# A change to a kernel

A Trainium2 kernel in raw Bass. Each change is traced through the code before it is run; then its result is given, and at the end why.

## The inputs

From the reference program:

~~~python
D_MODEL = 1024
BATCH = 1
SEQ = 512
DEPTH = 1
HEAD_DIM = 64
BRANCH_W = D_MODEL // 4
N_BRANCH = 4
N_HEADS = BRANCH_W // HEAD_DIM
SC_K = 3
SB_BLOCK = 128
SSM_GROUPS = 2
SSM_STATE = 64
SSM_CONV_K = 4
SSM_CHUNK = 256
SSM_CONV_DIM = BRANCH_W + 2 * SSM_GROUPS * SSM_STATE
MOBA_BLOCK = 256
MOBA_TOPK = 3
MOBA_QCHUNK = 128
SEQ_MULTIPLE = 256
FFN_HIDDEN = ((8 * D_MODEL + 3 * 256 - 1) // (3 * 256)) * 256
RMS_EPS = 1e-6
W_A_IN = 3 * BRANCH_W
W_B_IN = 3 * BRANCH_W
W_C_IN = BRANCH_W + SSM_CONV_DIM + N_HEADS
W_D_IN = 3 * BRANCH_W
W_G_IN = N_BRANCH * D_MODEL
IN_SPLITS = [W_A_IN, W_A_IN + W_B_IN, W_A_IN + W_B_IN + W_C_IN,
             W_A_IN + W_B_IN + W_C_IN + W_D_IN]
N_IN = W_A_IN + W_B_IN + W_C_IN + W_D_IN + W_G_IN
CHUNK = 64
EPS = 1e-6
ATT_HEADS = 16
ATT_KV_HEADS = 2
ATT_GROUP = ATT_HEADS // ATT_KV_HEADS
ATT_WIDTH = ATT_HEADS * HEAD_DIM
KV_WIDTH = ATT_KV_HEADS * HEAD_DIM
WINDOW = 128
WINDOW_CHUNKS = WINDOW // CHUNK
ROPE_THETA = 500000.0
def setup_inputs(seed=0):
    out = dict(first_inputs(seed))
    for name, value in second_inputs(seed + 1).items():
        if name != "x":
            out[name + "_2"] = value
    return out
def setup_inputs(seed=0):
    import zlib
    import numpy as np
    out = dict(_drawn_inputs(seed))
    spreads = {}
    factors = {'ssm_conv_b': 4.486,
     'ssm_norm_g': 6.155,
     'norm2_g': 4.616,
     'final_g': 2.75,
     'norm_g_2': 3.039,
     'b_merge_2': 24.563,
     'att_sinks_2': 64.0,
     'sg_b_2': 2.889,
     'sg_ln_g_2': 8.0,
     'sg_ln_b_2': 28.96}
    for name, (base, spread) in spreads.items():
        noise = np.random.default_rng([zlib.crc32(name.encode()), seed]).standard_normal(out[name].shape)
        drawn = base * np.exp(spread * noise) if base else spread * noise
        out[name] = __import__('jax').numpy.asarray(drawn.astype(out[name].dtype))
    for name, factor in factors.items():
        out[name] = (out[name] * factor).astype(out[name].dtype)
    return out
~~~

## The kernel

This version passes the check below. Parts that the changes do not touch are left out, as marked.

~~~python
import numpy as np
import concourse.bass as bass
from concourse import mybir
from contextlib import ExitStack
from dataclasses import dataclass
SEQ, DM = 512, 1024
P = 128
KD = DM // P
TT = SEQ // P
HEADS, DH = 4, 64
BW = HEADS * DH
FFN = 2816
# ... lines 13 to 16 left out
UC = 256
# ... lines 18 to 30 left out
for _n, _w in (("g1", 8), ("ca", 6), ("cw", 16), ("cb", 4), ("ng", 2), ("dsk", 2), ("g2", 8), ("fg", 8),
# ... lines 32 to 35 left out
NPAR = _at
# ... lines 37 to 55 left out
def build_program(nc, xt, par, cst1, cst2a, w_in, w_branch, w_o, w_gu, w_down, w_in2, sg_w, sg_b, ln_g,
# ... lines 57 to 62 left out
    with ctx:
# ... lines 64 to 67 left out
        def sem(name):
            if name not in sems:
                sems[name] = ctx.enter_context(nc.semaphore(name))
            return sems[name]
        raw = place("raw", [P, 2, 8, UC], 0)
        whi = place("whi", [P, 2, 8, UC], 16, f32r)
        wlo = place("wlo", [P, 2, 8, UC], 32, f32r)
# ... lines 75 to 77 left out
        xT = place("xT", [P, KD, SEQ], 60)
        hh = place("hh", [P, KD, SEQ], 76, f32r)
        hl = place("hl", [P, KD, SEQ], 92, f32r)
        c1 = place("c1", [P, 640], 108)
        ones_r = place("ones_r", [P, P], 110.5, f32r)
        prm = place("prm", [P, NPAR], 112)
# ... lines 84 to 176 left out
        y2h, y2l = hh, hl
# ... lines 178 to 213 left out
        ones = c1[:, 256:384]
        neg_strict = c1[:, 384:512]
        negmask = c1[:, 512:640]
        warm = place("warm", [P, P], U0)[:, :]
        def pcol(name, i, n=1):
            return prm[:, PAR[name][0] + i:PAR[name][0] + i + n]
# ... lines 220 to 233 left out
        mrl = sml[:, 144:148]
        wnm = sml[:, 148:156]
        wls = sml[:, 156:164]
        wsum = sml[:, 72:88]
        wmx = sml[:, 8:72].rearrange("p (m h e i) -> p m h e i", m=8, h=2, e=2)
        ln_sum = sml[:, 172:176]
        ln_neg = sml[:, 176:180]
        ln_sq = sml[:, 180:184]
        lrs = sml[:, 228:232]
        row_sq = sml[:, 172:180].rearrange("p (t h) -> p t h", h=2)
        row_b = sml[:, 180:184]
        row_sq2 = sml[:, 184:186]
        half_c = sml[:, 232:252]
        G = [ctx.enter_context(nc.psum_tensor(f"gemm{i}", [P, 512], f32)) for i in range(4)]
        mix01 = ctx.enter_context(nc.psum_tensor("mix01", [P, 1024], f32))
        M = [mix01[:, 0:512], mix01[:, 512:1024]] + [ctx.enter_context(nc.psum_tensor(f"mix{i}", [P, 512], f32)) for i in (2, 3)]
# ... lines 250 to 256 stand in the diff
        w_score = mix01[:, :].rearrange("p (h e c) -> p h e c", h=2, e=2)
        def w_min(v):
            return wnm[:, 4 * (v % 2):4 * (v % 2) + 4].rearrange("p (h e) -> p h e", h=2)
        def w_sums(v):
            return wsum[:, 8 * (v % 2):8 * (v % 2) + 8].rearrange("p (h e i) -> p h e i", h=2, e=2)
        def w_total(v):
            return wls[:, 4 * (v % 2):4 * (v % 2) + 4].rearrange("p (h e) -> p h e", h=2)
        def w_from(s):
            return P if s % TT == 0 else 0
        def za_tile(m):
            return za[:, m % 4, :] if m < 6 else za_last[:, m - 6, :]
        def as_f32(ap):
            return ap.bitcast(f32)
        def outer(row):
            return row.rearrange("p (c q) -> p c q", q=P)[:, 0::3, :]
        def halves(bank, row):
# ... lines 273 to 286 left out
        N_A, N_VV = 12, 8
        ORDER = (0, 2, 3, 1)
        N_B = 16
        n_b0, n_c0 = N_A, N_A + N_B
# ... lines 291 to 307 left out
        def tiles_before(n):
            return 2 * n + 2 * min(max(n - n_b0, 0), N_B)
# ... lines 310 to 333 left out
        def raw_block(u, f, k):
            return raw[:, u.n % 2, k * u.kt:(k + 1) * u.kt, f * P:(f + 1) * P]
# ... lines 336 to 379 left out
        BLOCK = {L_P1: whole(blk_v[0]), L_P5: [a[:, :, :] for a in blk_a], L_P2: whole(wide(raw, R3)), L_P3: whole(wide(raw, R2)),
                 L_P7: whole(blk_v[1]), L_P6: whole(blk_q), L_P4: whole(blk_w[R3])}
        LOW = {L_P1: whole(blk_v_lo[0]), L_P5: [a[:, :, :] for a in blk_a_lo], L_P2: whole(blk_r_lo[R3]), L_P3: whole(blk_r_lo[R2]),
               L_P7: whole(blk_v_lo[1]), L_P6: whole(blk_q_lo), L_P4: whole(wide(wlo, R3))}
        HIGH = {L_P1: x_hi[0], L_P5: wide(whi, R2), L_P2: wide(wlo, R2), L_P3: wide(whi, R3), L_P7: x_hi[1], L_P6: q_hi, L_P4: x_hi[0]}
# ... lines 385 to 389 left out
        N_SEVEN = len(SEVEN)
        C_END = SEVEN[-1].c0 + sums_of(SEVEN[-1].kind)
        p1_s, p5_s = (lambda t: blk_v[0][:, t, :]), (lambda t: blk_v[0][:, 2 + t, :])
        def kept(m):
            return slice(0, HALF if m < 4 else SEQ)
        K_GROUPS = (slice(0, 2), slice(2, 4))
        def later(ks):
            return slice(4 + ks.start, 4 + ks.stop)
        def raw_count(n):
            def dmas(m):
                return 2 if N_VV <= m < N_VV + 2 or n_b0 <= m < n_c0 or n_d0 <= m <= n_e0 else 1
            return 16 * sum(dmas(m) for m in range(n % 2, n + 1, 2))
        block = ctx.enter_context(nc.Block())
        @block.sync
        def _(sp):
            def load_x(i):
                sp.dma_start(xT[:, X_PIECES[i], :], xt[:, X_PIECES[i], :]).then_inc(sem(f"x_in{i}"), 16)
            def load(n, src, dst=None):
                sp.dma_start(raw[:, n % 2] if dst is None else dst, src).then_inc(sem(f"raw_in{n % 2}"), 16)
            def slot_free(n):
                if n >= 2:
                    sp.wait_ge(sem("lo_done"), 2 * (n - 1))
# ... lines 412 to 417 stand in the diff
                first_weights(q)
                load_x(q + 1)
            for n, c in enumerate(a_cols):
                if n >= 1:
                    slot_free(n)
                    if c is None:
                        for i, cv in enumerate((IN_VD, IN_VB)):
                            load(n, cols(w_in, cv, UC, 4 * (n - N_VV), 4), raw[:, n % 2, i::2, :])
                    else:
                        load(n, cols(w_in, c, UC))
                if n == 7:
                    sp.wait_ge(sem("ya"), 2)
                    sp.wait_ge(sem("silu"), 4)
                    for half, whole in ((bmx, bm), (cmx, cm)):
                        for to in (0, 64):
                            sp.dma_start(half[to:to + 64, :], whole[64 - to:P - to, :]).then_inc(sem("bc_swapped"), 16)
                    sp.wait_ge(sem("x_turned"), 1)
# ... lines 435 to 440 left out
                if n == 1:
                    sp.dma_start(c1[:, :], cst1).then_inc(sem("c1_in"), 16)
                    sp.dma_start(wdt_in[:, :, :], cols(w_in, IN_DT, HEADS)).then_inc(sem("wdt_in"), 16)
            def stream(n0, count, sources):
                with sp.Fori(0, count // 2) as i:
                    for j in range(2):
# ... lines 447 to 450 left out
                        sp.wait_ge(sem("lo_done"), 2 * u + 2 * (n0 - 1))
                        for src, dst in parts:
                            sp.dma_start(dst, src).then_inc(sem(f"raw_in{slot}"), 16)
            def tiles_of(w, c0, k0=0, k=KD, dst=raw, at=0):
# ... lines 455 to 461 left out
            for q, br in enumerate(ORDER[:2]):
                for u in range(4):
                    n = n_b0 + 4 * q + u
# ... lines 465 to 467 left out
                    if n == n_b0 + 1:
# ... lines 469 to 471 left out
                    if n == n_b0 + 5:
# ... lines 473 to 475 left out
            for q, br in enumerate(ORDER[2:], 2):
                stream(n_b0 + 4 * q, 4, both(tiles_of(w_in, IN_G + br * DM), tiles_of(w_branch[br], 0, 0, 2, raw_b)))
            stream(n_c0, 4, both(tiles_of(w_o, 0)))
            sp.wait_ge(sem("tile_done"), tiles_before(n_c0))
            for f, (n0, part, h0) in enumerate(ffn_units):
                half = part // 2
                stream(n0, part, lambda u, slot: [(cols(w_gu, (u + h0) * P + c, P), raw[:, slot, :, at:at + P])
                                                  for c, at in ((0, 0), (FFN, P))])
                def down_from(c0):
                    return both(tiles_of(w_down, c0, h0, half), tiles_of(w_down, c0, h0 + half, part - half, raw, half))
# ... lines 486 to 506 left out
            for k in (0, 4):
                load(n_e0, cols(w_in2, I2_K, UC, k, 4), raw[:, n_e0 % 2, k:k + 4])
            sp.wait_ge(sem("tile_done"), tiles_before(n_e0))
            sp.dma_start(wT[:, :, :], sg_w).then_inc(sem("wT_in"), 16)
            def stream_pairs(n0, first, second):
                with sp.Fori(0, 4) as p:
                    for j, (w, c0) in enumerate((first, second)):
# ... lines 514 to 516 left out
                        sp.wait_ge(sem("lo_done"), 4 * p + 2 * (n0 + j - 1))
                        sp.dma_start(raw[:, slot], src).then_inc(sem(f"raw_in{slot}"), 16)
# ... lines 519 to 545 left out
            def load_wide(u):
                slot = raw[:, (n_vs + u) % 2].rearrange("p (k a) c -> p k (a c)", a=2)
# ... lines 548 to 568 left out
            stream(n_gs + 6, 2, both(tiles_of(w_so, 2 * UC)))
            for i in range(2):
                slot_free(n_o2 + i)
                load(n_o2 + i, o2_block(4, 0) if i else o2_sums[SUM_4], wide(raw, (n_o2 + i) % 2))
            sp.wait_ge(sem("tile_done"), T_END)
            sp.wait_ge(sem("wT_in"), 208)
            sp.dma_start(blk_q[:, :, :], o2_sums[SUM_2]).then_inc(sem("wT_in"), 16)
            sp.dma_start(blk_w[R3][:, :, :], o2_block(4, 1)).then_inc(sem("wT_in"), 16)
            sp.wait_ge(sem("x_stored"), 128 + 64 * KD)
            for t in (2, 0, 1, 3):
                sp.dma_start(xr[t][:, :], x2_rows[t * P:(t + 1) * P, :]).then_inc(sem("rows_in"), 16)
            sp.wait_ge(sem("y2_sum"), KD)
            sp.dma_start(fg2b[:, :], fg2_row.partition_broadcast(P)).then_inc(sem("c2_in"), 16)
            for t, h, done, count in ((2, 0, "out_dve", 1), (2, 1, "out_act", 1), (3, 0, "out_dve", 2), (3, 1, "out_act", 2),
                                      (0, 0, "row_pre", 13), (0, 1, "out_dve", 3), (1, 1, "out_dve", 4)):
                sp.wait_ge(sem(done), count)
                sp.dma_start(out[t * P:(t + 1) * P, h * 512:(h + 1) * 512], xr[t][:, h * 512:(h + 1) * 512]).then_inc(sem("o_out"), 16)
            sp.wait_ge(sem("o_out"), 256)
        @block.gpsimd
        def _(pool):
            def rest(n, s, with_b=False):
                pool.wait_ge(sem("hi_done"), n + 1)
                if with_b:
                    a = lambda t: t[:, s].rearrange("p k c -> p (k c)")
                    nc.gpsimd.tensor_tensor(a(wlo_b), a(raw_b), as_f32(a(whi_b)), ALU.subtract)
                for j in range(2):
                    for k in (0, 4):
                        a = lambda t: t[:, s, k:k + 4, j * P:(j + 1) * P]
                        last = nc.gpsimd.tensor_tensor(a(wlo), a(raw), as_f32(a(whi)), ALU.subtract)
                    last.then_inc(sem("lo_done"), 1)
            def rests(n0, n1, with_b=False):
                if (n1 - n0) // 2:
                    with pool.Fori(0, (n1 - n0) // 2) as i:
                        for s in range(2):
# ... lines 603 to 613 stand in the diff
            sub, mult = ALU.subtract, ALU.mult
            def plain_rest(u, b, f, k):
                return nc.gpsimd.tensor_tensor(part_of(wlo, u, b), raw_block(u, f, k), as_f32(part_of(whi, u, b)), sub)
            def first_rests(u):
                pool.wait_ge(sem("s_hi"), 5 * u.w + 1)
                plain_rest(u, A11, 0, 0)
                plain_rest(u, A12, 0, 1).then_inc(sem("lo_done"), 1)
            def fourth_rest(u):
                pool.wait_ge(sem("hi_done"), u.n + 1)
                pool.wait_ge(sem("s_made"), 3 * u.w + 3)
                plain_rest(u, A22, 1, 1).then_inc(sem("lo_done"), 1)
            def third_sum(u):
                pool.wait_ge(sem(f"raw_in{u.n % 2}"), raw_count(u.n))
                if u.w:
                    pool.wait_ge(sem("s3_lo"), u.w)
                nc.gpsimd.tensor_tensor(third_of(u), raw_block(u, 0, 0), raw_block(u, 1, 0), sub).then_inc(sem("s3_made"), 1)
            def third_rest(u):
                pool.wait_ge(sem("s_hi"), 5 * u.w + 4)
                nc.gpsimd.tensor_tensor(part_of(wlo, u, S3), third_of(u), as_f32(part_of(whi, u, S3)), sub)\
# ... lines 633 to 636 left out
            def seven_group(units, after):
# ... lines 638 to 644 left out
                for u, nx in zip(units, units[1:] + [None]):
# ... lines 646 to 655 left out
                    else:
                        rest(u.n + 1, (u.n + 1) % 2)
                after(units[-1])
            for f, (n0, part, h0) in enumerate(ffn_units):
                seven_group(HIDDEN[f], hidden)
                rests(n0 + part + 1, HIDDEN[f + 1][0].n if f < len(FFN_PARTS) - 1 else n_e0)
            def no_product(u):
                return
            rests(n_e0, n_ga)
            pool.wait_ge(sem("t_made"), 5)
            seven_group(SECOND, no_product)
            def block_rest(i):
                pool.wait_ge(sem("s_hi"), HIGH_AT[i])
                for k in range(4):
                    h, c = k // 2, k % 2
                    last = nc.gpsimd.tensor_tensor(LOW[i][h][:, c, :], BLOCK[i][h][:, c, :], as_f32(HIGH[i][:, k, :]), sub)
                last.then_inc(sem("s3_lo"), 1)
            rests(n_gs + 5, n_gs + 6)
            block_rest(L_P1)
            rests(n_gs + 6, N_UNITS)
# ... lines 676 to 722 left out
        def _(pe):
            mm = nc.tensor.matmul
            def gemm_fm(T, n, s, xh, xl, kts, col, first, whi_=whi, wlo_=wlo, hooks=None, ready=None):
# ... lines 726 to 729 left out
                if first:
                    pe.wait_ge(sem("hi_done"), n + 1)
# ... lines 732 to 739 left out
                if whi_ is whi:
                    pe.wait_ge(sem("lo_done"), 2 * n + 1 + col // P)
# ... lines 742 to 746 left out
            def wide_unit(n, half, T0, hook):
                s = n % 2
                for t in range(TT):
# ... lines 750 to 752 left out
                    if t == 0:
                        pe.wait_ge(sem("hi_done"), n + 1)
                    for i in range(4):
                        w = whi[:, s, 2 * i:2 * i + 2, :].rearrange("p a c -> p (a c)")
                        mm(o, hh[:, 4 * half + i, tok], w, start=(half == 0 and i == 0), stop=False)
                        mm(o, hl[:, 4 * half + i, tok], w, start=False, stop=False)
                    if t == 0:
                        pe.wait_ge(sem("lo_done"), 2 * n + 2)
                    for i in range(4):
                        w = wlo[:, s, 2 * i:2 * i + 2, :].rearrange("p a c -> p (a c)")
                        last = mm(o, hh[:, 4 * half + i, tok], w, start=False, stop=(half == 1 and i == 3))
                    if half == 1:
                        last.then_inc(sem("tile_done"), 1)
                    elif t == TT - 1:
                        last.then_inc(sem("half_done"), 1)
                    hook(t)
            def unit_fm(n, xh=hh, xl=hl, kts=KD, after=None, hooks=None, ready=None):
# ... lines 770 to 774 left out
            def unit_last_k(n, xh, xl, kts, ready, between=None, between_at=0, hooks=None):
                last_k, s = kts - 1, n % 2
                tiles = [(bank_of(tiles_before(n) + j), j * P) for j in range(2)]
                for j, (bank, col) in enumerate(tiles):
                    pe.wait_ge(sem("tile_free"), free_before(tiles_before(n) + j))
                    if j == 0:
                        pe.wait_ge(sem("hi_done"), n + 1)
                    for k in range(last_k):
                        if j == 0:
                            pe.wait_ge(sem(ready[0]), ready[1] + k + 1)
                        w = whi[:, s, k, col:col + P]
# ... lines 786 to 789 left out
                    pe.wait_ge(sem("lo_done"), 2 * n + 1 + j)
                    for k in range(last_k):
                        mm(bank[:, :], wlo[:, s, k, col:col + P], xh[:, k, :], start=False, stop=False)
                    if between and j == between_at:
                        between()
                pe.wait_ge(sem(ready[0]), ready[1] + kts)
                for bank, col in tiles:
                    w = whi[:, s, last_k, col:col + P]
                    mm(bank[:, :], w, xh[:, last_k, :], start=False, stop=False)
                    mm(bank[:, :], w, xl[:, last_k, :], start=False, stop=False)
                    mm(bank[:, :], wlo[:, s, last_k, col:col + P], xh[:, last_k, :], start=False, stop=True).then_inc(sem("tile_done"), 1)
            def first_unit():
                pe.wait_ge(sem("warm"), 1)
                for i in range(WARM):
                    mm(G[0][:, 0:P], warm, warm, start=True, stop=True)
                def products(w, x, k, start=False, stop=False):
                    for j in range(2):
                        last = mm(G[j][:, :], w[:, 0, k, j * P:(j + 1) * P], x[:, k, :], start=start, stop=stop)
                        if stop:
                            last.then_inc(sem("tile_done"), 1)
# ... lines 810 to 827 stand in the diff
                pe.wait_ge(sem("sq_sum"), KD)
                mm(M[0][:, :], ones_r[:, :], x_sqh[:, :], start=True, stop=False)
                mm(M[0][:, :], ones_r[:, :], x_sql[:, :], start=False, stop=True).then_inc(sem("r_ps"), 1)
            def st_dt():
                pe.wait_ge(sem("wdt"), 1)
                for k in range(KD):
                    o = M[0][32 * (k % 4):32 * (k % 4) + 32, :]
                    last = mm(o, wdt[:, k, :], xT[:, k, :], start=(k < 4), stop=(k >= 4), tile_position=(0, 32 * (k % 4)))
                last.then_inc(sem("dt_ps"), 1)
            def st_dtT():
                pe.wait_ge(sem("dt_f"), 1)
                for t in range(TT):
                    last = nc.tensor.transpose(M[0][:, t * P:(t + 1) * P], dtf[:, t * P:(t + 1) * P], ident)
                last.then_inc(sem("dt_ps"), 1)
            def st_acs():
                pe.wait_ge(sem("adt"), 1)
                mm(M[3][:, 0:TT * HEADS], u_incl, adt, start=True, stop=False)
                pe.wait_ge(sem("adt"), 2)
                mm(M[3][:, HEADS:TT * HEADS], ones, adt_past, start=False, stop=True).then_inc(sem("acs_ps"), 1)
# ... lines 847 to 875 left out
            def st_mn(g):
                if g:
                    pe.wait_ge(sem("yrstd"), g)
                else:
                    pe.wait_ge(sem("warm"), 2)
                pe.wait_ge(sem("ysq_lo"), g + 1)
                mm(M[1][:, :], ones_r[:, :], msqh[:, g, :], start=True, stop=False)
                mm(M[1][:, :], ones_r[:, :], msql[:, g, :], start=False, stop=True).then_inc(sem("ysum_ps"), 1)
# ... lines 884 to 949 left out
            for n in range(N_A):
# ... lines 951 to 954 left out
                elif n == 0:
                    first_unit()
                elif n == 1:
                    gemm_fm(2, 1, 1, hh, hl, KD, 0, True)
                    gemm_fm(3, 1, 1, hh, hl, KD, P, False, hooks={4: sum_squares})
                else:
                    unit_fm(n, after=after)
            for i in range(N_B):
                n = n_b0 + i
                s = n % 2
                yhi, ylo = ((yh[0], yl[0]), (yh[1], yl[1]), (ydh, ydl), (yh[0], yl[0]))[i // 4]
                for j in range(2):
                    T = tiles_before(n) + 2 * j
                    gemm_fm(T, n, s, hh, hl, KD, j * P, j == 0)
# ... lines 969 to 975 left out
            def seven_products(u, x, ready):
# ... lines 977 to 979 left out
                def product(o, b, xi, lo_ready=None):
                    if b in ready:
                        pe.wait_ge(sem(ready[b][0]), ready[b][1])
                    for k in range(u.kt):
                        wk = part_of(whi, u, b)[:, k, :]
                        mm(o, wk, x(xi, k)[0], start=(k == 0), stop=False)
                        mm(o, wk, x(xi, k)[1], start=False, stop=False)
                    if lo_ready:
                        pe.wait_ge(sem("lo_done"), lo_ready)
                    for k in range(u.kt):
                        last = mm(o, part_of(wlo, u, b)[:, k, :], x(xi, k)[0], start=False, stop=(k == u.kt - 1))
# ... lines 991 to 1006 left out
                pe.wait_ge(sem("hi_done"), n + 1)
# ... lines 1008 to 1017 left out
            def normed(xi, k):
                if xi < 3:
                    kt, tok = ((k, slice(0, HALF)), (k + 4, slice(0, HALF)), (k + 4, slice(HALF, SEQ)))[xi]
                    return hh[:, kt, tok], hl[:, kt, tok]
                return t_hi[:, xi - 3, k, :], t_lo[xi - 3][:, k, :]
            for f, (n0, part, h0) in enumerate(ffn_units):
                if f == 0:
                    def sum_rows():
                        pe.wait_ge(sem("warm"), 2)
                        pe.wait_ge(sem("acc0_lo"), 2)
                        mm(M[0][:, :], ones_r[:, :], acc0h[:, :], start=True, stop=False)
                        mm(M[0][:, :], ones_r[:, :], acc0l[:, :], start=False, stop=True).then_inc(sem("norm_ps"), 1)
                    unit_last_k(n0, hh, hl, KD, ("h_lo", KD), sum_rows)
# ... lines 1031 to 1037 left out
            def sum_both():
                pe.wait_ge(sem("acc0_lo"), 6)
                for i in range(2):
                    mm(M[i][:, :], ones_r[:, :], acc12h[i][:, :], start=True, stop=False)
                    last = mm(M[i][:, :], ones_r[:, :], acc12l[i][:, :], start=False, stop=True)
                last.then_inc(sem("norm_ps"), 1)
            unit_last_k(n_e0, hh, hl, KD, ("h_lo", 2 * KD))
# ... lines 1045 to 1105 left out
            for p in range(4):
                n = n_qz + 2 * p
                for u in range(2):
                    for j in range(2):
                        gemm_fm(tiles_before(n + u) + j, n + u, (n + u) % 2, hh, hl, KD, j * P, j == 0,
# ... lines 1111 to 1119 left out
            def normed_2(xi, k):
                if xi < 3:
                    kt, tok = ((k, slice(0, HALF)), (k + 4, slice(0, HALF)), (k + 4, slice(HALF, SEQ)))[xi]
                    return hh[:, kt, tok], hl[:, kt, tok]
                if xi == 6:
                    return hh[:, k, HALF:], hl[:, k, HALF:]
# ... lines 1126 to 1173 left out
            last_product(L_P1, B1, hh[:, 0:4, left], hl[:, 0:4, left])
# ... lines 1175 to 1178 left out
            last_product(L_P2, B3, hh[:, 4:8, left], hl[:, 4:8, left])
            last_product(L_P3, B4, hh[:, 4:8, right], hl[:, 4:8, right])
# ... lines 1181 to 1185 left out
            last_product(L_P4, B3, hh[:, 0:4, right], hl[:, 0:4, right], tiles=1)
            pe.wait_ge(sem("c_sum"), C_END + 4)
            last_tile(L_P4, (B3[1], B4[1]), hh[:, 0:4, right], hl[:, 0:4, right])
        @block.scalar
        def _(act):
            fn = nc.scalar.activation
            def split(n, i=0):
# ... lines 1193 to 1195 left out
                if n in FIRST_HALF:
                    act.wait_ge(sem("half_done"), FIRST_HALF.index(n) + 1)
                elif n >= 2:
                    act.wait_ge(sem("tile_done"), 4 * i + tiles_before(n - 1))
                s = n % 2
                a = lambda t: t[:, s].rearrange("p k c -> p (k c)")
                if n_b0 <= n < n_c0:
                    fn(a(whi_b), a(raw_b), ACT.Copy)
                fn(a(whi), a(raw), ACT.Copy).then_inc(sem("hi_done"), 1)
            links = [0]
            def link(ins):
                links[0] += 1
                ins.then_inc(sem("act_link"), 1)
                act.wait_ge(sem("act_link"), links[0])
            def rsqrt(dst, mean_of, n):
                link(fn(dst, mean_of, ACT.Ln, scale=1.0 / n, bias=pcol("eps", 0)))
# ... lines 1212 to 1218 stand in the diff
            for m in range(KD):
                for i, piece in enumerate(X_PIECES):
                    if piece.start == m:
                        act.wait_ge(sem(f"x_in{i}"), 16)
                fn(hh[:, m, :], xT[:, m, :], ACT.Copy, scale=pcol("g1", m)).then_inc(sem("h_hi"), 1)
                q = (m + 1) // 2
                if m % 2 and q < 4:
                    act.wait_ge(sem(FIRST_IN[q]), 16)
                    if q == 1:
                        act.wait_ge(sem("first_hi"), 1)
                    fn(whi[:, 0, 2 * q:2 * q + 2], raw[:, 0, 2 * q:2 * q + 2], ACT.Copy).then_inc(sem("first_hi" if q < 3 else "hi_done"), 1)
            def squares(ms):
                for m in ms:
                    if m >= 5:
                        act.wait_ge(sem("sq_sum"), m - 4)
                    fn(M[m % 4][:, :] if m else x_sq[:, :], xT[:, m, :], ACT.Square).then_inc(sem("x_sq"), 1)
# ... lines 1235 to 1242 left out
            fn(ealog, pcol("alog", 0, 4), ACT.Exp).then_inc(sem("R"), 1)
# ... lines 1244 to 1346 left out
            for i in range(N_B):
                n = n_b0 + i
# ... lines 1349 to 1359 left out
            for p in range(4):
                for j in range(2):
# ... lines 1362 to 1367 left out
                    fn(hh[:, m, :], xT[:, m, :], ACT.Copy, scale=pcol("g2", m)).then_inc(sem("h_hi"), 1)
                    fn(SQ0[m % 2][:, :], xT[:, m, :], ACT.Square).then_inc(sem("sq12"), 1)
                    fn(hn[:, m, :], xT[:, m, :], ACT.Copy, scale=pcol("g2", m)).then_inc(sem("hn"), 1)
# ... lines 1371 to 1378 left out
            def first_his(u):
# ... lines 1380 to 1384 left out
                for b in ((A11, A12) if u.kt < 4 else (None,)):
                    if b is None:
                        last = fn(blocks(whi, u.base, A11, 2), raw[:, u.n % 2, :, 0:P], ACT.Copy)
                    else:
                        last = fn(part_of(whi, u, b), raw_block(u, 0, b), ACT.Copy)
                last.then_inc(sem("s_hi"), 1)
            def fourth_hi(u):
                if not u.first:
                    act.wait_ge(sem("part_ps"), 5 * u.w - 1)
                fn(part_of(whi, u, A22), raw_block(u, 1, 1), ACT.Copy).then_inc(sem("hi_done"), 1)
            def sum_hi(u, b):
# ... lines 1396 to 1400 left out
                elif b == S2:
# ... lines 1402 to 1407 left out
                elif b == S3:
# ... lines 1409 to 1415 left out
                fn(part_of(whi, u, b), src, ACT.Copy).then_inc(sem("s_hi"), 1)
# ... lines 1417 to 1422 left out
            def split_after(u):
# ... lines 1424 to 1426 left out
                fn(whi[:, n % 2], raw[:, n % 2], ACT.Copy).then_inc(sem("hi_done"), 1)
# ... lines 1428 to 1463 left out
            for f, (n0, part, h0) in enumerate(ffn_units):
# ... lines 1465 to 1486 left out
                for m in range(KD):
# ... lines 1488 to 1491 left out
                    fn(hh[:, m, :], xT[:, m, :], ACT.Copy, scale=fgng[:, m:m + 1]).then_inc(sem("h_hi"), 1)
                    if m % 2 and m < KD - 1:
                        split(n + 2)
                    fn(SQ1[m % 2][:, :], xT[:, m, :], ACT.Square)
                    fn(SQ2[m % 2][:, :], xT[:, m, :], ACT.Square, scale=pcol("fg", m)).then_inc(sem("sq12"), 1)
# ... lines 1497 to 1499 left out
            link(fn(r1[:, :], M[0][:, :], ACT.Ln, scale=1.0 / DM, bias=pcol("eps", 0)))
# ... lines 1501 to 1512 left out
            def w_exp(v):
# ... lines 1514 to 1522 left out
                for h in range(2):
                    last = fn(w_sums(v)[:, h, :, 1], w_min(v)[:, h, :], ACT.Exp, bias=pcol("sink", 2 * (v // 2) + h))
# ... lines 1525 to 1594 left out
            for high, src in zip(quadrants(hh), quadrants(hn2)):
# ... lines 1596 to 1606 left out
            def second_act(u):
                kind, p = second_of(u)
                for j in range(2):
# ... lines 1610 to 1612 left out
                    elif kind == "z":
                        fn(zb[:, j, :], zb[:, j, :], ACT.Silu).then_inc(sem("zs_act"), 1)
                    else:
                        g = tiles2(out_of(u))[:, j, :]
                        fn(g, g, ACT.Sigmoid, bias=pcol("bm", (8 if kind == "g" else 0) + 2 * p + j)).then_inc(sem("gm_act"), 1)
# ... lines 1618 to 1724 left out
        def _(dve):
            v = nc.vector
            tt, ts, stt = v.tensor_tensor, v.tensor_scalar, v.scalar_tensor_tensor
# ... lines 1728 to 1732 left out
            def tile_ready(T):
                dve.wait_ge(sem("tile_done"), T + 1)
            def scaled(T, dst, scale=None):
                tile_ready(T)
                if scale is None:
                    ins = tt(dst, bank_of(T)[:, :], R[:, :], ALU.mult)
                else:
                    ins = stt(out=dst, in0=bank_of(T)[:, :], scalar=scale, in1=R[:, :], op0=ALU.mult, op1=ALU.mult)
                ins.then_inc(sem("tile_free"), 1)
                dve.wait_ge(sem("tile_free"), T + 1)
            def scaled_tm(T, dsts, w):
                tile_ready(T)
                for i, (t, dst) in enumerate(dsts):
                    last = ts(dst, G[T % 4][:, i * w:(i + 1) * w], rcol[:, t:t + 1], None, ALU.mult)
                last.then_inc(sem("tile_free"), 1)
            v.memset(warm, 0.0).then_inc(sem("warm"), 1)
# ... lines 1749 to 1764 stand in the diff
            tt(fgng, pcol("fg", 0, 8), pcol("ng2", 0, 8), ALU.mult)
            v.memset(cbuf[:, :, 0:2], 0.0)
            link(v.memset(xbuf[:, :, 0:3], 0.0))
            link(v.memset(wdt[:, :, :], 0.0))
            dve.wait_ge(sem("wdt_in"), 16)
            tt(wdt[:, :, 0:HEADS], wdt_in[:, :, :], pcol("g1", 0, KD).unsqueeze(2).broadcast_to((P, KD, HEADS)), ALU.mult)\
                .then_inc(sem("wdt"), 1)
            def conv_a(f):
                link(tt(cbuf[:, f, 2:], cbuf[:, f, 2:], xa[:, f, :], ALU.mult))
                link(ts(xa[:, f, :], cbuf[:, f, 0:SEQ], pcol("ca", f), None, ALU.mult))
                for k in (1, 2):
                    link(stt(out=xa[:, f, :], in0=cbuf[:, f, k:k + SEQ], scalar=pcol("ca", 2 * k + f), in1=xa[:, f, :],
                             op0=ALU.mult, op1=ALU.add))
                tt(xa[:, f, :], xa[:, f, :], bgate[:, f, :], ALU.mult).then_inc(sem("ya"), 1)
            def silu_out(i, dst, val):
                dve.wait_ge(sem("sig"), i + 1)
                stt(out=dst, in0=etmp[:, :], scalar=1.0, in1=val, op0=ALU.add, op1=ALU.mult).then_inc(sem("silu"), 1)
            conv_dst = [xs[:, 0, :], xs[:, 1, :], bm[:, :], cm[:, :]]
            def conv_c(f):
                d = conv_dst[f]
                link(ts(d, xbuf[:, f, 0:SEQ], half_c[:, f:f + 1], half_c[:, 16 + f:17 + f], ALU.mult, ALU.add))
                for k in (1, 2, 3):
                    last = stt(out=d, in0=xbuf[:, f, k:k + SEQ], scalar=half_c[:, 4 * k + f:4 * k + f + 1], in1=d, op0=ALU.mult, op1=ALU.add)
# ... lines 1788 to 1793 left out
            def st_dtT():
# ... lines 1795 to 1797 left out
                tt(by_head, by_head, pcol("dtb", 0, 4).unsqueeze(1).broadcast_to((P, TT, HEADS)), ALU.add).then_inc(sem("dt_f"), 1)
# ... lines 1799 to 1807 left out
                for d in (15, 13, 11, 9, 7, 5, 3):
                    link(stt(out=dtq, in0=dtq, scalar=1.0 / d, in1=dts2, op0=ALU.add, op1=ALU.mult))
                link(stt(out=dtq, in0=dtq, scalar=1.0, in1=dts, op0=ALU.add, op1=ALU.mult))
                link(ts(dtv, dtv, 0.0, None, ALU.max))
                link(stt(out=dtv, in0=dtq, scalar=2.0, in1=dtv, op0=ALU.mult, op1=ALU.add))
                dve.wait_ge(sem("R"), 2)
                stt(out=adt.rearrange("p (t h) -> p t h", h=HEADS), in0=dtv.rearrange("p (t h) -> p t h", h=HEADS), scalar=-1.0,
# ... lines 1815 to 1851 left out
            def st_mh2(h):
# ... lines 1853 to 1855 left out
                for part, acc in halves(M[0], xs[r, f, :]):
                    last = stt(out=part, in0=part, scalar=prm[r, PAR["dsk"][0] + f:PAR["dsk"][0] + f + 1], in1=acc, op0=ALU.mult, op1=ALU.add)
# ... lines 1858 to 1862 left out
            def st_ml(g):
                dve.wait_ge(sem("y_sq"), 2 * g + 2)
                tt(msql[:, g, :], msq[:, g, :], as_f32(msqh[:, g, :]), ALU.subtract).then_inc(sem("ysq_lo"), 1)
            def st_mn(g):
                dve.wait_ge(sem("yrstd"), g + 1)
                stt(out=sz[:, g, :], in0=sz[:, g, :], scalar=pcol("ng", g), in1=mrs[:, g, :], op0=ALU.mult, op1=ALU.mult)\
                    .then_inc(sem("yn"), 1)
                dve.wait_ge(sem("yc_hi"), g + 1)
                tt(yl[1][:, g, :], sz[:, g, :], as_f32(yh[1][:, g, :]), ALU.subtract).then_inc(sem("yc_lo"), 1)
# ... lines 1872 to 1891 left out
            def out_lo(hi_name, dst_h, dst_l, name, h):
                f, r = h // 2, head_rows(h)
                dve.wait_ge(sem(hi_name), h + 1)
                his = halves(M[3], as_f32(dst_h[r, f, :]))
# ... lines 1896 to 1931 left out
            for n in range(N_A):
                for j in range(2):
# ... lines 1934 to 1936 left out
                    elif n == 1:
# ... lines 1938 to 1942 left out
                    elif n == 2:
                        scaled(T, cbuf[:, j, 2:])
                        if j == 1:
                            for f in range(2):
                                conv_a(f)
                            for f in range(2):
                                dve.wait_ge(sem("ya_hi"), f + 1)
                                tt(yl[0][:, f, :], xa[:, f, :], as_f32(yh[0][:, f, :]), ALU.subtract).then_inc(sem("ya_lo"), 1)
                    elif n in (3, 4):
# ... lines 1952 to 1954 left out
                    elif n == 5:
                        scaled(T, sz[:, j, :], 0.5)
                    elif n in (6, 10):
                        scaled(T, (qd if n == 6 else qb)[:, j, :], DH ** -0.5)
                    elif n in (7, 11):
                        scaled(T, (kd if n == 7 else kb)[:, j, :])
                    elif n == N_VV + 1:
# ... lines 1962 to 1972 left out
            for i in range(N_B):
                n, br = n_b0 + i, i // 4
                for j in range(2):
                    t, T = 2 * i + j, tiles_before(n_b0 + i) + 2 * j
# ... lines 1977 to 1981 left out
                    if br == 0:
                        stt(out=merged[:, m, :], in0=g, scalar=1.0, in1=G[(T + 1) % 4][:, :], op0=ALU.add, op1=ALU.mult)\
                            .then_inc(sem("tile_free"), 1)
                    else:
                        stt(out=g, in0=g, scalar=1.0, in1=G[(T + 1) % 4][:, :], op0=ALU.add, op1=ALU.mult)\
# ... lines 1987 to 1989 left out
                        if br == 3:
                            last.then_inc(sem("m_sum"), 1)
                            for mm_ in ([m - 1] if m else []) + ([m] if m == KD - 1 else []):
                                dve.wait_ge(sem("m_hi"), mm_ + 1)
                                stt(out=ml[:, mm_, :], in0=merged[:, mm_, :], scalar=0.5, in1=as_f32(mh[:, mm_, :]),
# ... lines 1995 to 2004 left out
            def add_residual(T, m):
                tile_ready(T)
                tt(xT[:, m, :], xT[:, m, :], G[T % 4][:, :], ALU.add).then_inc(sem("tile_free"), 1)
            for m in range(KD):
                add_residual(tiles_before(n_c0) + m, m)
                dve.wait_ge(sem("h_hi"), KD + m + 1)
                stt(out=hl[:, m, :], in0=xT[:, m, :], scalar=pcol("g2", m), in1=as_f32(hh[:, m, :]),
                    op0=ALU.mult, op1=ALU.subtract).then_inc(sem("h_lo"), 1)
# ... lines 2013 to 2020 left out
            tt(acc0l[:, :], acc0[:, :], as_f32(acc0h[:, :]), ALU.subtract).then_inc(sem("acc0_lo"), 1)
# ... lines 2022 to 2027 left out
            def t_rest(i):
                dve.wait_ge(sem("t_hi"), (1, 2, 4, 3)[i])
                tt(t_lo[i][:, :, :], t_sum[i][:, :, :], as_f32(t_hi[:, i]), ALU.subtract).then_inc(sem("t_lo"), 1)
# ... lines 2031 to 2033 left out
            def add_down(T, m):
                tile_ready(T)
                link(tt(G[T % 4][:, :], G[T % 4][:, :], R[:, :], ALU.mult))
                tt(xT[:, m, :], xT[:, m, :], G[T % 4][:, :], ALU.add).then_inc(sem("tile_free"), 1)
# ... lines 2038 to 2046 left out
            def first_hidden_lo(n, h):
                dve.wait_ge(sem("act_hi"), h + 1)
                tt(al[:, h, :], fu_t[:, n % 2, :], as_f32(ah[:, h, :]), ALU.subtract).then_inc(sem("act_lo"), 1)
# ... lines 2050 to 2057 left out
            def sum_rest(u, b):
                hi = {S1: 2, S2: 3, S4: 5}[b]
                dve.wait_ge(sem("s_hi"), 5 * u.w + hi)
                tt(part_of(wlo, u, b), sum_view(u, b), as_f32(part_of(whi, u, b)), ALU.subtract).then_inc(sem("s_lo"), 1)
# ... lines 2062 to 2064 left out
            def hidden_lo(u):
                h = hidden_of(u)
                dve.wait_ge(sem("act_hi"), h + 1)
                tt(al[:, h - ffn_h0(u), :], up_of(u), as_f32(ah[:, h - ffn_h0(u), :]), ALU.subtract).then_inc(sem("act_lo"), 1)
# ... lines 2069 to 2118 left out
            for f, (n0, part, h0) in enumerate(ffn_units):
# ... lines 2120 to 2157 left out
                for m in range(KD):
# ... lines 2159 to 2161 left out
                    dve.wait_ge(sem("h_hi"), 2 * KD + m + 1)
                    stt(out=hl[:, m, :], in0=xT[:, m, :], scalar=fgng[:, m:m + 1], in1=as_f32(hh[:, m, :]),
                        op0=ALU.mult, op1=ALU.subtract).then_inc(sem("h_lo"), 1)
# ... lines 2165 to 2171 left out
            for i, acc in enumerate((acc1, acc2)):
                dve.wait_ge(sem("acc0_lo"), 3 + i)
                tt(acc12l[i][:, :], acc[:, :], as_f32(acc12h[i][:, :]), ALU.subtract).then_inc(sem("acc0_lo"), 1)
# ... lines 2175 to 2187 left out
            stt(out=key_s[:, :], in0=G[T % 4][:, :], scalar=DH ** -0.5, in1=cs2[:, 1, :], op0=ALU.mult, op1=ALU.mult)\
                .then_inc(sem("key_s"), 1)
            for kv in range(2):
                for half in range(2):
                    r = slice(64 * kv, 64 * kv + 64)
                    last = stt(out=k2[64 * half:64 * half + 64, kv, :], in0=G[T % 4][r, :], scalar=DH ** -0.5, in1=cs2[r, 0, :],
# ... lines 2194 to 2200 left out
            def attention_consts():
                v.memset(w_score[0:64, :, :, 192:256], NEG)
                v.memset(w_score[64:P, :, :, 0:64], NEG)
                for e in range(2):
                    last = ts(wmx[:, :, :, e, 1], pcol("sink", 0, 16).rearrange("p (m h) -> p m h", h=2), -1.0, None, ALU.mult)
# ... lines 2206 to 2238 left out
            def w_rest(m):
                dve.wait_ge(sem("at_hi"), m + 1)
                tt(atl[:, m, :], att_t[:, :], as_f32(ath[:, m, :]), ALU.subtract).then_inc(sem("at_lo"), 1)
# ... lines 2242 to 2256 left out
            def gate_attention(p):
                for m in (2 * p, 2 * p + 1):
                    dve.wait_ge(sem("za_e"), m + 1)
                    stt(out=za_tile(m), in0=za_e[:, m % 2, :], scalar=1.0, in1=za_tile(m), op0=ALU.add, op1=ALU.mult)\
                        .then_inc(sem("za"), 1)
                dve.wait_ge(sem("za"), 2 * p + 2)
            for p in range(4):
# ... lines 2264 to 2280 left out
                def turn_x(m):
# ... lines 2282 to 2284 left out
                    v.transpose(x_turned[m % 4][:, :], xT[:, m, :]).then_inc(sem("x_turned"), 1)
                def scale_x(j):
                    m = 2 * p + j
                    stt(out=xT[:, m, :], in0=xT[:, m, :], scalar=pcol("fg", m), in1=r1[:, :], op0=ALU.mult, op1=ALU.mult)\
# ... lines 2289 to 2340 left out
            def layer_norm_first(t):
                dve.wait_ge(sem("ln_rs"), 1)
                link(stt(out=vg[:, t, :], in0=vg[:, t, :], scalar=ln_neg[:, t:t + 1], in1=lng[:, :], op0=ALU.add, op1=ALU.mult))
            def layer_norm_second(t):
                stt(out=vg[:, t, :], in0=vg[:, t, :], scalar=lrs[:, t:t + 1], in1=lnb[:, :], op0=ALU.mult, op1=ALU.add)\
                    .then_inc(sem("vb_ready"), 1)
            def normed_input():
                for k in range(KD):
                    if k == 4:
                        layer_norm_means()
                    last = stt(out=hn2[:, k, :], in0=xT[:, k, :], scalar=pcol("ng2", k), in1=r2[:, :], op0=ALU.mult, op1=ALU.mult)
# ... lines 2352 to 2359 left out
            def input_rests():
                for i in range(3):
                    dve.wait_ge(sem("t_hi"), i + 5)
                    tt(u_lo[:, i], u_sum[:, i], as_f32(u_hi[:, i]), ALU.subtract).then_inc(sem("t_lo"), 1)
            def split_rest(i):
                dve.wait_ge(sem("t_hi"), i + 8)
                tt(quadrants(hl)[i], quadrants(hn2)[i], as_f32(quadrants(hh)[i]), ALU.subtract).then_inc(sem("t_lo"), 1)
# ... lines 2367 to 2402 left out
            def mixed_rests(p):
                for m in (2 * p, 2 * p + 1):
                    dve.wait_ge(sem("sg_hi"), m + 1)
                    tt(sgl[:, m, :], sgt[:, m % 2, :], as_f32(sgh[:, m, :]), ALU.subtract).then_inc(sem("sg_lo"), 1)
            def mixed_before(u):
# ... lines 2408 to 2410 left out
                elif kind == "u":
# ... lines 2412 to 2414 left out
                elif kind == "g" and p == 0:
                    mixed_rests(3)
            def mixed_after(u):
# ... lines 2418 to 2420 left out
                elif kind == "z":
# ... lines 2422 to 2429 left out
            def gated_rest(m):
                dve.wait_ge(sem("y2_hi"), m + 1)
                tt(y2l[:, m, kept(m)], y2[:, m, kept(m)], as_f32(y2h[:, m, kept(m)]), ALU.subtract).then_inc(sem("y2_lo"), 1)
# ... lines 2433 to 2438 left out
            def late_rests(g):
                ks = K_GROUPS[g]
                dve.wait_ge(sem("t_hi"), 16 + 3 * g)
                for i in (1, 2):
                    tt(o_lo[i][:, ks], o_sum[i][:, ks], as_f32(u_hi[:, i, ks]), ALU.subtract).then_inc(sem("t_lo"), 1)
                tt(y2l[:, ks, HALF:], y2[:, ks, HALF:], as_f32(y2h[:, ks, HALF:]), ALU.subtract).then_inc(sem("t_lo"), 1)
            def block_rest(i):
                dve.wait_ge(sem("s_hi"), HIGH_AT[i])
                for h in range(2):
                    last = tt(LOW[i][h], BLOCK[i][h], as_f32(HIGH[i][:, 2 * h:2 * h + 2, :]), ALU.subtract)
# ... lines 2449 to 2453 left out
            def first_rest(g):
                ks = slice(2 * g, 2 * g + 2)
                dve.wait_ge(sem("t_hi"), 12 + g)
                tt(o_lo[0][:, ks], o_sum[0][:, ks], as_f32(u_hi[:, 0, ks]), ALU.subtract).then_inc(sem("t_lo"), 1)
            seven_group(SECOND, lambda u: None, mixed_before, (), mixed_after)
            for g in range(2):
                gated_tile(2 * g)
                gated_rest(2 * g)
                if g:
                    first_rest(0)
# ... lines 2464 to 2468 left out
            first_rest(1)
# ... lines 2470 to 2490 left out
            def row_out(t, h, root):
                dve.wait_ge(sem("R2"), root)
                o = half_of(t, h)
                stt(out=o, in0=o, scalar=rcol[:, t:t + 1], in1=fg2b[:, h * 512:(h + 1) * 512], op0=ALU.mult, op1=ALU.mult)\
# ... lines 2495 to 2522 left out
            stt(out=row_b[:, 1:2], in0=row_sq2[:, 0:1], scalar=1.0 / DM, in1=row_b[:, 1:2], op0=ALU.mult, op1=ALU.add)\
# ... lines 2524 to 2526 left out
def constants():
    i = np.arange(P)
    f = np.float32
    cst1 = np.concatenate([np.eye(P, dtype=f), (i[:, None] <= i[None, :]).astype(f), np.ones((P, P), f),
# ... lines 2531 to 2535 left out
    cos, sin = np.ones((64, SEQ), f), np.zeros((64, SEQ), f)
# ... lines 2537 to 2540 left out
def kernel(x, norm1_g, w_in, conv_a_w, ssm_conv_w, ssm_conv_b, ssm_dt_bias, ssm_a_log, ssm_d, ssm_norm_g, w_branch,
# ... lines 2542 to 2547 left out
    par = np.ascontiguousarray(np.concatenate([
# ... lines 2549 to 2554 left out
    arrays = {
        "xt": a(x)[0].T.reshape(KD, P, SEQ).transpose(1, 0, 2), "par": par, "cst1": cst1, "cst2a": cst2a, "w_in": a(w_in)[0], "w_branch": a(w_branch)[0],
# ... lines 2557 to 2568 left out
~~~

## The check

Each version is built for the chip and then run in the instruction-level simulator with its race detector on. The run must end, and the outputs must be finite and agree with the reference within bounds. A version can fail by a data race, a semaphore race, a deadlock, NaN or inf, wrong values, a read of memory that it has not written, or a refusal by the build. The simulator fills memory that was never written with NaN and refuses most reads of bytes that still belong to an earlier tile. The race detector takes semaphore waits and drains, with what follows from them, as order. Queue order serves between TensorE's matmuls and transposes, except in the row-tile case below; on another engine it does not order a compute instruction's write after an earlier compute instruction's read, whatever the distance. It also counts as data races, when nothing orders them, two engines on one PSUM bank and 32-partition quadrant, reads included; two matmuls from different row tiles of one tiling mode into one bank and quadrant; and two Pool instructions in which different Q7 cores both read or both write the same 16 partitions, the cores being counted from each operand's start partition. A wait on an engine's compute instruction covers its earlier compute instructions. Most reads of SBUF or PSUM bytes last written under another tensor's name are refused, padding included.

## Change 1, to the kernel above

~~~diff
--- before.py
+++ after.py
@@ -250,7 +250,7 @@
         SQ0, SQ1, SQ2 = M[0:2], M[0:2], M[2:4]
         X_PIECES = (slice(0, 1), slice(1, 2), slice(2, 4), slice(4, 6), slice(6, 8))
         FIRST_IN = ("first_raw0", "first_raw1", "first_raw2", "raw_in0")
-        WARM = 9
+        WARM = 10
         STEPS = KD * TT
         W_AT = ((12,), (4, 20), (12,), (4, 20))
         W_END = STEPS + 5
@@ -412,6 +412,7 @@
             a_cols = (IN_XA, IN_BG, IN_CG, IN_X, IN_BC, IN_Z, IN_QD, IN_KD, None, None, IN_QB, IN_KB)
             def first_weights(q):
                 sp.dma_start(raw[:, 0, 2 * q:2 * q + 2], cols(w_in, IN_XA, UC, 2 * q, 2)).then_inc(sem(FIRST_IN[q]), 16)
+            sp.dma_start(prm[:, :], par).then_inc(sem("start_in"), 16)
             load_x(0)
             load_x(1)
             for q in range(1, 4):
@@ -603,11 +604,6 @@
                             rest(2 * i + n0 + s, (n0 + s) % 2, with_b)
                 if (n1 - n0) % 2:
                     rest(n1 - 1, (n1 - 1) % 2, with_b)
-            for q in range(4):
-                pool.wait_ge(sem("first_hi" if q < 3 else "hi_done"), q + 1 if q < 3 else 1)
-                a = lambda t: t[:, 0, 2 * q:2 * q + 2]
-                last = nc.gpsimd.tensor_tensor(a(wlo), a(raw), as_f32(a(whi)), ALU.subtract)
-                last.then_inc(sem("lo_done" if q % 2 else "first_lo"), 1)
             rests(1, n_b0)
             rests(n_b0, n_c0, True)
             rests(n_c0, HIDDEN[0][0].n)
@@ -810,18 +806,19 @@
                 def low_products(q):
                     pe.wait_ge(sem("lo_done" if q % 2 else "first_lo"), q // 2 + 1)
                     for k in (2 * q, 2 * q + 1):
-                        products(wlo, hh, k, stop=(k == KD - 1))
+                        products(wlo, hh, k)
                 for q in range(4):
                     pe.wait_ge(sem("first_hi" if q < 3 else "hi_done"), q + 1 if q < 3 else 1)
                     for k in (2 * q, 2 * q + 1):
                         pe.wait_ge(sem("h_hi"), k + 1)
                         products(whi, hh, k, start=(k == 0))
                     if q:
-                        low_products(q - 1)
+                        low_products(q)
                     for k in (2 * q, 2 * q + 1):
                         pe.wait_ge(sem("h_lo"), k + 1)
-                        products(whi, hl, k)
-                low_products(3)
+                        products(whi, hl, k, stop=(k == KD - 1))
+                    if not q:
+                        low_products(q)
             def sum_squares():
                 pe.wait_ge(sem("c1_in"), 16)
                 pe.wait_ge(sem("warm"), 2)
@@ -1212,7 +1209,6 @@
                 return fn(dst, dst, ACT.Exp, scale=-0.5)
             def sigmoid(dst, src, scale=1.0):
                 return fn(dst, src, ACT.Tanh, scale=scale)
-            act.dma_start(prm[:, :], par).then_inc(sem("start_in"), 16)
             act.dma_start(raw[:, 0, 0:2], cols(w_in, IN_XA, UC, 0, 2)).then_inc(sem(FIRST_IN[0]), 16)
             act.preload_act_table_set(EXP_LN)
             act.wait_ge(sem("start_in"), 16)
@@ -1749,16 +1745,25 @@
             dve.wait_ge(sem(FIRST_IN[0]), 16)
             v.tensor_copy(whi[:, 0, 0:2], raw[:, 0, 0:2]).then_inc(sem("first_hi"), 1)
             dve.wait_ge(sem("start_in"), 16)
-            for m in range(KD):
-                dve.wait_ge(sem("h_hi"), m + 1)
-                stt(out=hl[:, m, :], in0=xT[:, m, :], scalar=pcol("g1", m), in1=as_f32(hh[:, m, :]),
-                    op0=ALU.mult, op1=ALU.subtract).then_inc(sem("h_lo"), 1)
-            dve.wait_ge(sem("c1_in"), 16)
-            v.tensor_copy(ones_r[:, :], ones).then_inc(sem("warm"), 1)
+            def first_rest(q):
+                dve.wait_ge(sem("first_hi" if q < 3 else "hi_done"), q + 1 if q < 3 else 1)
+                tt(wlo[:, 0, 2 * q:2 * q + 2], raw[:, 0, 2 * q:2 * q + 2], as_f32(whi[:, 0, 2 * q:2 * q + 2]), ALU.subtract)\
+                    .then_inc(sem("lo_done" if q % 2 else "first_lo"), 1)
+            for q in range(4):
+                if q:
+                    first_rest(q)
+                for m in (2 * q, 2 * q + 1):
+                    dve.wait_ge(sem("h_hi"), m + 1)
+                    stt(out=hl[:, m, :], in0=xT[:, m, :], scalar=pcol("g1", m), in1=as_f32(hh[:, m, :]),
+                        op0=ALU.mult, op1=ALU.subtract).then_inc(sem("h_lo"), 1)
+                if not q:
+                    first_rest(q)
             for m in range(1, KD):
                 dve.wait_ge(sem("x_sq"), m + 1)
                 tt(x_sq[:, :], x_sq[:, :], M[m % 4][:, :], ALU.add).then_inc(sem("sq_sum"), 1)
                 dve.wait_ge(sem("sq_sum"), m)
+            dve.wait_ge(sem("c1_in"), 16)
+            v.tensor_copy(ones_r[:, :], ones).then_inc(sem("warm"), 1)
             dve.wait_ge(sem("x_sq"), KD + 1)
             tt(x_sql[:, :], x_sq[:, :], as_f32(x_sqh[:, :]), ALU.subtract).then_inc(sem("sq_sum"), 1)
             ts(half_c, pcol("cw", 0, 20), 0.5, None, ALU.mult)
~~~

### Trace

1. Hunks in order.
 - `WARM` goes from 9 to 10: dummy matmuls into `G[0]`.
 - SP now issues the `prm` DMA (`start_in`) ahead of `load_x(0)`.
 - Pool loses the four subtractions for unit 0 (`wlo` slot 0, `first_lo`, `lo_done`) with their waits.
 - PE `first_unit` reorders low products and moves `stop` to the last `hl` product (banks `G[0]`, `G[1]`, `tile_done`).
 - ACT loses the `prm` DMA.
 - DVE gains `first_rest(q)`, interleaved with the `hl` writes; the `ones_r` copy with `warm` moves after the square sums.

2. `WARM`. The matmuls are `start=True, stop=True` on `warm`, written by `v.memset(warm, 0.0).then_inc(sem("warm"), 1)` and waited by PE at 1. The first real product has `start=(k == 0)` in `G[0]` and overwrites. The Trainium skill's PSUM page says a first matmul clears the bank's written bits. One more dummy changes no value.

3. `prm` DMA. Both ACT and DVE keep `wait_ge(sem("start_in"), 16)` before `pcol("g1", ...)`. The DMA has one increment of 16 and sits before any SP wait. The two DMAs left on ACT's front do not read it. Closed.

4. Does the DVE/ACT handshake for unit 0 cycle? DVE copies `whi[:, 0, 0:2]` and sets `first_hi`=1. q=0: `h_hi` 1 and 2, then `first_rest(0)` waits `first_hi`>=1, its own earlier increment. ACT, at m=1, waits `first_hi`>=1, then converts piece 1, giving 2. DVE q=1 waits 2, q=2 waits 3 (ACT at m=3 and m=5 converts pieces 2 and 3). The mapping is q=(m+1)//2: m=1 gives 1, m=3 gives 2, m=5 gives 3, the last incrementing `hi_done`. DVE q=3 waits `hi_done`>=1, then `h_hi` 7 and 8 from ACT's m=6, 7. ACT needs nothing of DVE here beyond `first_hi`=1. No cycle.

5. PE against those counts. q=0: `first_hi`>=1, high products k=0,1, then `h_lo` 1 and 2, then `low_products(0)` with `first_lo`>=1. DVE makes h_lo 1, 2, then first_lo 1: same order. q=1: `lo_done`>=1, then h_lo 3, 4; DVE does first_rest(1) first. q=2: `first_lo`>=2. q=3: `lo_done`>=2, then h_lo 7, 8. Orders agree throughout, so no deadlock there.

6. Sums. Each k from 0 to 7 gets whi·hh, wlo·hh and whi·hl once. Only k=0 whi·hh has start; only k=7 whi·hl has stop, and it is the last matmul into each bank; `tile_done` rises by 2 there, as before. Earlier products with `stop` false do not increment. Values are unchanged apart from rounding order.

7. New operands. `tt(wlo..., raw..., as_f32(whi...))` has three SBUF operands starting at partition 0, shape [128, 2, 256]; an f32r output of a DVE subtract is the form `hl` already uses. `whi` pieces are written by DVE (q=0) or ACT (q=1..3), each waited. `raw` pieces were loaded before the conversions that DVE waits for. The later `def first_rest(g)` in the same Python function rebinds the name only after these four calls have been traced.

8. Slot reuse. SP's `slot_free(2)` waits `lo_done`>=2, which is DVE's first_rest(3); that instruction covers DVE's earlier ones, so reads of `raw` slot 0 end first. ACT's `split(2)` writes `whi` slot 0 after `tile_done`>=2, which follows PE's `lo_done`>=2 and so DVE's reads. Pool's write of `wlo` slot 0 for unit 2 waits `hi_done`>=3, behind that ACT instruction. Ordered, given that `lo_done`=2 means DVE's second increment.

9. That condition is the question: can Pool's first increment of `lo_done` stand in for DVE's second? Before, Pool made both and queue order served. Now `rests(1, n_b0)` opens with `pool.wait_ge(sem("hi_done"), n + 1)`, so Pool starts unit 1 at `hi_done`>=2, which is ACT's `split(1)`. For n=1 the printed body of `split` has no `tile_done` wait, and nothing in Pool up to its unit 1 waits on DVE directly.

10. An indirect order exists: ACT's `squares` waits `sq_sum` >= m-4 for m>=5, and DVE's `sq_sum` increments come after first_rest(3) in its stream; a wait on an engine's compute instruction covers its earlier compute instructions. If any square with m>=5 precedes `split(1)` in ACT's stream, the chain is first_rest(3), `sq_sum`=1, `squares`, `split(1)`, `hi_done`=2, Pool's `lo_done`. The calls stand in lines 1235-1242, left out. If `split(1)` is issued before m=5, the chain is missing and the waits of 1 and 2 could be met by a foreign increment. The printed lines do not decide this.

11. `ones_r` move. `sum_squares` waits `warm`>=2 and then `sq_sum`>=KD; DVE gives sq_sum 1..7, then `c1_in`, `ones_r`, then sq_sum 8. The square sums read `x_sq` and `M` banks only, not `ones_r`. `c1_in` comes from SP at n==1, after `slot_free(1)`, which waits for nothing. The squares write `M[m % 4]` with bank reuse guarded by `sq_sum` and `x_sq` as before. Does the delayed `sq_sum` stall something DVE needs? DVE's first rests depend on `h_hi`, `first_hi`, `hi_done`=1, all issued by ACT before `squares`, except the first `first_hi`, which is DVE's own. No cycle.

12. Weighing. Data, sums, stop flags and handshakes close. The riskiest new access is the `lo_done` increment by DVE beside Pool's, closed if ACT's squares with their `sq_sum` wait precede `split(1)`; a semaphore race is the only competing fault, and no printed line establishes it. The forecast is a pass, with that race as the strong alternative.

Verdict before the run: it passes the check (chance of passing: 54 in 100).

### Result

The version failed with a semaphore race.

~~~text
SemaphoreRace: Pool (I-996) increments semaphore 112:lo_done from 2 to 3 and is not ordered after PE (I-1744)'s wait for it >= 1, which can be met by DVE (I-12103) (incremented it to 1) and also by this update: on hardware the wait may pass after either.
~~~

## Trying a fix

Step 10 names this race: the PE wait for `lo_done` >= 1 counts DVE's increment to 1, while Pool's 2-to-3 increment from `rests(1, n_b0)` is ordered after neither. Pool must first wait for both DVE increments; its own entry covers every wait of 1 or 2.

~~~diff
--- before.py
+++ after.py
@@ -605,4 +605,5 @@
                 if (n1 - n0) % 2:
                     rest(n1 - 1, (n1 - 1) % 2, with_b)
+            pool.wait_ge(sem("lo_done"), 2)
             rests(1, n_b0)
             rests(n_b0, n_c0, True)
~~~

Only DVE's two increments can meet Pool's wait for 2, so Pool's first increment follows both, which also makes PE's waits for 1 and 2 and SP's `slot_free(2)` exact. DVE's `first_rest(3)` needs only ACT's `hi_done` and `h_hi`, nothing of Pool, so no cycle arises and no count changes. The remaining risk is a second fault in the unprinted lines around `squares` or the later `warm` increment. Chance of passing: 88 in 100.

The patched version passed the check.

The run confirms that the wait for 2 removes the reported race and brings no deadlock or wrong value; the patched version was not run on a chip. It is a cure. Pool's unit 1 may no longer overlap DVE's unit 0 rests. "Pool must first wait" is too strong, since a separate semaphore would do too. "needs only" is also too strong: DVE's stream first passes `dve.wait_ge(sem("start_in"), 16)` and `first_hi` waits, none from Pool.

## Why change 1 failed

A wait for at least a count does not see which engine raised it. An increment that it did not count is safe once ordered after that wait, or after the increments that it counted. Before the change Pool made the increments of `lo_done` printed here, so one queue kept them in order. Without an order, PE could on a chip be released before DVE writes `wlo`; that was not tried.

The trace in hindsight. Steps 9 and 10 found the semaphore, both producers and the order needed: a chain from DVE's rests through `sq_sum` and `split(1)` to Pool would have been enough, although it says nothing of PE's wait. The run shows that this order is missing; which left-out line decides it is not shown.

Step 12's "no printed line establishes it" weighed the gap the wrong way. The printed lines gave two producers, only `hi_done` before Pool's rests, and in `split` a `tile_done` wait under `elif n >= 2:`, so none printed for unit 1. Only lines left out could have supplied an order.

A useful contrast is `first_hi`, which DVE raises first and ACT next: there `act.wait_ge(sem("first_hi"), 1)` puts ACT's update after the one that PE's first wait counted.

Step 5 compared PE's counts with DVE's increments alone, leaving Pool out. Step 3 miscounts: after the change one DMA, that of `raw`, is printed at ACT's front, not two; nothing hung on it. The patched version supplies the missing order in one printed line.

To carry over. When a change moves some increments of a semaphore to a second engine while the first engine still raises it, check each wait on it: every increment that the wait is not meant to count must be ordered after that wait, or after the updates meant to meet it, and the order must be found in the code, not supposed.
